# A change to a kernel

A Trainium2 kernel in Tile. Each change is traced through the code before it is run; then its result is given, and at the end why.

## The inputs

From the reference program:

~~~python
D_MODEL = 1024
BATCH = 1
SEQ = 256
DEPTH = 1
ATT_HEADS = 8
ATT_HEAD_DIM = D_MODEL // ATT_HEADS
ATT_WIDTH = ATT_HEADS * ATT_HEAD_DIM
MOBA_BLOCK = 256
MOBA_TOPK = 3
Q_CHUNK = 16
REL_BUCKETS = 32
REL_MAX_DIST = 128
ML_HEADS = 4
ML_HEAD_DIM = D_MODEL // ML_HEADS
ML_WIDTH = ML_HEADS * ML_HEAD_DIM
ML_CHUNK = 64
CONV_WIDTH = 4
EPS = 1e-6
NEG_INF = -1e30
SPLIT = [ATT_WIDTH] * 4 + [ML_WIDTH] * 5 + [ML_HEADS, ML_HEADS] + [D_MODEL, D_MODEL]
D_IN = sum(SPLIT)
SPLIT_IDX = tuple(int(i) for i in np.cumsum(SPLIT)[:-1])
kernel_name = 'moba_mlstm_gated_hybrid'
_drawn_inputs = setup_inputs
def setup_inputs(seed: int = 0) -> dict:
    key = jax.random.key(seed)
    ks = jax.random.split(key, 18)
    f32 = jnp.float32
    def nrm(k, shape, s):
        return jax.random.normal(k, shape, f32) * s
    D = D_MODEL
    return {
        'x': nrm(ks[0], (BATCH, SEQ, D), 1.0),
        'c': nrm(ks[1], (BATCH, D), 1.0),
        'w_ada': nrm(ks[2], (DEPTH, D, 3 * D), 0.5 * D ** -0.5),
        'b_ada': nrm(ks[3], (DEPTH, 3 * D), 0.02),
        'norm_w': 1.0 + nrm(ks[4], (DEPTH, D), 0.02),
        'w_in': nrm(ks[5], (DEPTH, D, D_IN), D ** -0.5),
        'q_norm_w': 1.0 + nrm(ks[6], (DEPTH, ATT_HEAD_DIM), 0.02),
        'k_norm_w': 1.0 + nrm(ks[7], (DEPTH, ATT_HEAD_DIM), 0.02),
        'rel_bias': nrm(ks[8], (REL_BUCKETS, ATT_HEADS), 0.5),
        'conv_w': nrm(ks[9], (DEPTH, CONV_WIDTH, 2 * ML_WIDTH), CONV_WIDTH ** -0.5),
        'conv_b': nrm(ks[10], (DEPTH, 2 * ML_WIDTH), 0.02),
        'b_igate': nrm(ks[11], (DEPTH, ML_HEADS), 0.1),
        'b_fgate': jnp.linspace(3.0, 6.0, ML_HEADS, dtype=f32)[None, :] + nrm(ks[12], (DEPTH, ML_HEADS), 0.1),
        'ml_norm_w': 1.0 + nrm(ks[13], (DEPTH, ML_WIDTH), 0.02),
        'w_att_proj': nrm(ks[14], (DEPTH, ATT_WIDTH, D), ATT_WIDTH ** -0.5),
        'w_ml_proj': nrm(ks[15], (DEPTH, ML_WIDTH, D), ML_WIDTH ** -0.5),
        'w_out': nrm(ks[16], (DEPTH, D, D), D ** -0.5),
    }
def setup_inputs(seed=0):
    import zlib
    import numpy as np
    out = dict(_drawn_inputs(seed))
    spreads = {}
    factors = {'b_ada': 3.751,
     'norm_w': 8.0,
     'q_norm_w': 8.0,
     'k_norm_w': 8.0,
     'rel_bias': 2.821,
     'conv_b': 8.0,
     'b_igate': 8.0,
     'ml_norm_w': 8.0}
    for name, (base, spread) in spreads.items():
        noise = np.random.default_rng([zlib.crc32(name.encode()), seed]).standard_normal(out[name].shape)
        drawn = base * np.exp(spread * noise) if base else spread * noise
        out[name] = __import__('jax').numpy.asarray(drawn.astype(out[name].dtype))
    for name, factor in factors.items():
        out[name] = (out[name] * factor).astype(out[name].dtype)
    return out
~~~

## The kernel

This version passes the check below. Parts that the changes do not touch are left out, as marked.

~~~python
import math
from contextlib import ExitStack
import concourse.bass as bass
import concourse.tile as tile
from concourse import mybir
from concourse._compat import with_exitstack
from concourse.masks import make_identity
F32 = mybir.dt.float32
F32R = mybir.dt.float32r
AF = mybir.ActivationFunctionType
OP = mybir.AluOpType
AX = mybir.AxisListType
D = 1024
S = 256
KT = 8
AH, AD = 8, 128
MH, MD = 4, 256
EPS = 1e-6
NEG = -1e30
BUCKETS = 32
RING, WS_AT = 1152, 80
COL = dict(qa=0, ka=1024, va=2048, za=3072, qm=4096, km=5120, vm=6144, zm=7168, om=8192,
           ig=9216, fg=9220, ga=9224, gm=10248)
D_IN = 11272
P_NW, P_SH, P_SC, P_GT, NPRM = 0, 8, 16, 24, 32
# ... lines 26 to 31 left out
WARM = 1
KX = 248
NR = 1536 + KX + 8
def rel_bucket_starts():
    first, ratio = BUCKETS // 2, math.log(128 / (BUCKETS // 2))
    out = []
    for dist in range(S):
        if dist < first:
            out.append(dist)
        else:
            out.append(min(first + int(math.log(dist / first) / ratio * (BUCKETS - first) + 1e-9),
                           BUCKETS - 1))
    return out
@with_exitstack
def tile_hybrid(ctx: ExitStack, tc: tile.TileContext, x, c, params, params2, rel_t, w_row, ada_mod, ada_gate,
                w_in, w_att_proj, w_ml_proj, w_out, out):
    nc = tc.nc
    PS = bass.MemoryType.PSUM
# ... lines 50 to 55 left out
    consts = ctx.enter_context(tc.tile_pool(name="consts", bufs=1))
    rawp = ctx.enter_context(tc.tile_pool(name="rawp", bufs=6))
    dram = ctx.enter_context(tc.tile_pool(name="dram", bufs=1, space=bass.MemoryType.DRAM))
    ctx.enter_context(tc.manual_schedule())
    ident = consts.tile([128, 128], F32, name="ident")
    ones = consts.tile([128, 128], F32, name="ones")
    prm = consts.tile([128, NPRM], F32, name="prm")
    prm2 = consts.tile([128, NPRM2], F32, name="prm2")
    relT = consts.tile([AH, BUCKETS], F32, name="relT")
    rvec = consts.tile([AH, 384], F32, name="rvec")
    hTh = consts.tile([128, KT, S], F32R, name="hTh")
    hTl = consts.tile([128, KT, S], F32R, name="hTl")
    Ab = consts.tile([128, KT], F32, name="Ab")
    Bb = consts.tile([128, KT], F32, name="Bb")
    b1 = consts.tile([128, KT], F32, name="b1")
    mhalf = consts.tile([128, 16], F32, name="mhalf")
    qns = consts.tile([128, 1], F32, name="qns")
    ssx = consts.tile([128, 2], F32, name="ssx")
    rsx = consts.tile([128, 2], F32, name="rsx")
    rvd = dram.tile([32, AH, 384], F32, name="rvd")
    bgt = prm2[:36, P_G:P_G + 1]
    p1 = ExitStack()
    ph = p1.enter_context(tc.tile_pool(name="ph1", bufs=1, reuse_waits="tile"))
    pp = p1.enter_context(tc.tile_pool(name="ps1", bufs=1, space=PS))
    xt = ph.tile([128, 2, D], F32, name="xt")
    xnT = ph.tile([128, KT, S], F32, name="xnT")
# ... lines 82 to 91 left out
    adat, wrow, wsp, hf = {}, {}, {}, {}
    def load_ada(k):
        t = ph.tile([128, 2, D], F32, name="adat", bufs=4)
        for s in (1, 0):
            nc.sync.dma_start(t[:, s], ada_mod[k, s])
        adat[k] = t
    def load_row(k):
        t = rawp.tile([128, 2048], F32, name="raw")
        for c0, c1 in ((0, 512), (512, NR)) if k < 4 else ((0, NR),):
            nc.sync.dma_start(t[:, c0:c1], w_row[k, :, c0:c1])
        wrow[k] = t
    def modulation(k):
        kc = slice(k, k + 1)
        for s, m, b, r in ((1, prm[:, P_NW + k:P_NW + k + 1], b1[:, kc], Ab), (0, 1.0, prm[:, P_SH + k:P_SH + k + 1], Bb)):
            nc.vector.tensor_tensor_reduce(sq[:, 1], adat[k][:, s], cb, m, b, OP.mult, OP.add, r[:, kc])
    sums = {}
    def modulation_sum(k, s):
        if s:
            sums[k] = ph.tile([128, 2], F32, name="sums", bufs=2)
        nc.vector.tensor_tensor_reduce(sq[:, 1], adat[k][:, s], cb, 1.0, 0.0, OP.mult, OP.add, sums[k][:, s:s + 1])
    def modulation_scale(k):
        kc = slice(k, k + 1)
        nc.scalar.activation(Ab[:, kc], sums[k][:, 1:2], AF.Identity, scale=prm[:, P_NW + k:P_NW + k + 1], bias=b1[:, kc])
    def modulation_shift(k):
        kc = slice(k, k + 1)
        nc.scalar.activation(Bb[:, kc], sums[k][:, 0:1], AF.Identity, bias=prm[:, P_SH + k:P_SH + k + 1])
    def modulate(k, parts="ij"):
        kc = slice(k, k + 1)
        if "i" in parts:
            nc.scalar.activation(hTh[:, k], xnT[:, k], AF.Identity, scale=Ab[:, kc], bias=Bb[:, kc])
        if "j" not in parts:
            return
        hf[k] = ph.tile([128, S], F32, name="hf", bufs=2)
        nc.scalar.activation(hf[k], xnT[:, k], AF.Identity, scale=Ab[:, kc], bias=Bb[:, kc])
    def modulate_low(k):
        nc.vector.tensor_tensor(hTl[:, k], hf[k], hTh[:, k].bitcast(F32), op=OP.subtract)
    def split_hi(k, c0, c1, copy=nc.scalar.copy):
        if k not in wsp:
            wsp[k] = (ph.tile([128, NR], F32R, name="wrh", bufs=3), ph.tile([128, NR], F32R, name="wrl", bufs=3))
        copy(wsp[k][0][:, c0:c1], wrow[k][:, c0:c1])
    def split_low(k, e, c0, c1):
        h, l = wsp[k]
        cs = slice(c0, c1)
        e.tensor_tensor(l[:, cs], wrow[k][:, cs], h[:, cs].bitcast(F32), op=OP.subtract)
    def mm_row(k, ch, passes=(0, 1, 2)):
        h, l = wsp[k]
        n = 512 if ch < 3 else NR - 1536
        cs = slice(ch * 512, ch * 512 + n)
        ops = ((hTh, h), (hTl, h), (hTh, l)) if ch else ((hTh, h), (hTh, l), (hTl, h))
        for i in passes:
            a, b = ops[i]
            for t in range(2):
                nc.tensor.matmul(pm[ch][:, t], a[:, k, t * 128:(t + 1) * 128], b[:, cs],
                                 start=k == 0 and i == 0 and (ch < 3 or t == 0),
                                 stop=k == KT - 1 and i == 2 and (ch < 3 or t == 1), skip_group_check=ch == 3)
    lp = [0]
    def next_loads(n):
        while n and lp[0] < len(P1_LOADS):
            (load_ada if P1_LOADS[lp[0]][0] == "A" else load_row)(int(P1_LOADS[lp[0]][1]))
            lp[0] += 1
            n -= 1
    next_loads(4)
    diag = ph.tile([128, 2, 128], F32, name="diag")
    sq = ph.tile([128, 2, D], F32, name="sq")
    cb = ph.tile([128, D], F32, name="cb")
    pp.tile([128, 512], F32, name="aux1")
    pp.tile([128, 1024], F32, name="pm1")
    pp.tile([128, 512], F32, name="pg")
    pw = pp.tile([128, 2, 512], F32, name="warm", tag="pm0")
    def keep_clock(n):
        for _ in range(n):
            nc.tensor.matmul(pw[:, 0, 0:128], ident, ident, start=True, stop=True)
    keep_clock(WARM)
    pc = [pp.tile([128, 512], F32, name="pc0", tag="pg"), pp.tile([128, D], F32, name="pc1", tag="pm2")]
    for n in range(2):
        nc.tensor.matmul(pc[n][:, 0:512], ones[0:1, :], crow[:, n * 512:(n + 1) * 512], start=True, stop=True)
    def root(t):
        nc.gpsimd.tensor_tensor(rsx[:, t:t + 1], ssx[:, t:t + 1], mhalf[:, 0:1], op=OP.pow)
    nc.vector.tensor_tensor_reduce(sq[:, 0], xt[:, 0], xt[:, 0], 1.0 / D, EPS, OP.mult, OP.add, ssx[:, 0:1])
    root(0)
    nc.scalar.activation(sq[:, 1], xt[:, 1], AF.Square, scale=1.0 / 32, accum_out=ssx[:, 1:2])
    nc.gpsimd.tensor_scalar(ssx[:, 1:2], ssx[:, 1:2], EPS, None, op0=OP.add)
    root(1)
    for n in range(2):
        nc.vector.tensor_copy(cb[:, n * 512:(n + 1) * 512], pc[n][:, 0:512])
    nc.vector.scalar_tensor_tensor(b1, prm[:, P_SC:P_SC + 8], 1.0, prm[:, P_NW:P_NW + 8], op0=OP.add, op1=OP.mult)
    for t in range(2):
        nc.scalar.activation(diag[:, t], ident, AF.Copy, scale=rsx[:, t:t + 1])
    xps = {}
    def x_transposes(kp):
        pa = pp.tile([128, 2, 256], F32, name="xps", tag=("pm1", "aux1", "pg", "aux1")[kp])
        for t in range(2):
            for kk in range(2):
                k = 2 * kp + kk
                o, v = pa[:, kk, t * 128:(t + 1) * 128], xt[:, t, k * 128:(k + 1) * 128]
                nc.tensor.matmul(o, v, diag[:, t], start=t == 0 and kk == 0, stop=t == 1 and kk == 1,
                                 skip_group_check=True)
        xps[kp] = pa
    def x_copy(kp):
        nc.scalar.copy(xnT[:, 2 * kp:2 * kp + 2, :], xps[kp])
    pm = [None, None, None, None]
    def open_banks(last):
        if last:
            pm[3] = pp.tile([128, 2, NR - 1536], F32, name="pg")
        for i in () if last else (0, 1, 2):
            pm[i] = pp.tile([128, 2, 512], F32, name=f"pm{i}", tag=f"pm{i}")
    def some(*what):
        return lambda k: [mm_row(k, ch, (i,)) for ch, i in what]
    def rel_prep(part):
        bk = rel_bucket_starts()
        for b in range(8 * part, 8 * part + 8):
            ds_ = [d for d in range(S) if bk[d] == b]
            m0, m1 = 255 - max(ds_), 255 - min(ds_) + 1
            nc.gpsimd.tensor_copy(rvec[:, m0:m1], relT[:, b:b + 1].to_broadcast([AH, m1 - m0]))
    def late_params():
        nc.sync.dma_start(prm2, params2)
    def q_scale():
        nc.vector.tensor_scalar(qns, prm2[:, P_QN:P_QN + 1], AD ** -0.5, None, op0=OP.mult)
    def rel_write():
        nc.sync.dma_start(rvd.rearrange("b h m -> h b m"), rvec[:, None, :].to_broadcast([AH, 32, 384]))
    for step in P1_STEPS:
        op, k = step[0], int(step[1])
        if op == "L":
            next_loads(k)
        else:
            dict(C=modulation, H=modulate, R=rel_prep, K=keep_clock, T=x_transposes, t=x_copy, B=open_banks,
                 w=lambda k: split_hi(k, 0, 512), x=lambda k: split_hi(k, 512, 1024), y=lambda k: split_hi(k, 1024, NR),
                 U=lambda k: split_low(k, nc.vector, 0, 512), z=lambda k: split_low(k, nc.vector, 512, 1024),
# ... lines 220 to 222 left out
                 P=lambda k: mm_row(k, 0), Q=lambda k: mm_row(k, 1, (0, 1)), q=lambda k: mm_row(k, 1, (2,)),
                 N=lambda k: mm_row(k, 2), M=lambda k: mm_row(k, 3),
                 n=some((2, 0), (2, 1), (3, 0), (3, 1)), m=some((2, 2), (3, 2)),
                 e=some((0, 0), (0, 1), (0, 2), (1, 0), (1, 1), (1, 2), (2, 0), (2, 1), (3, 0), (3, 1), (2, 2), (3, 2))
                 )[op](k)
    chunks = []
    def seg(kind, src, c0, name, stat=None):
        for hf in range(2):
            chunks.append(dict(kind=kind, src=src, c0=c0, half=hf, n=512, name=name, stat=stat))
    chunks.append(dict(kind="tok", src=win, c0=COL["ka"] + KX, half=1, n=512 - KX, name="ka", stat=None))
    seg("tok", win, COL["va"], "va")
    seg("ws", win, COL["za"], "za")
    seg("ws", win, COL["qm"], "qm")
    seg("ws", win, COL["km"], "km")
    seg("ws", watt, 0, "att", "ya")
    seg("tok", win, COL["zm"], "zm")
    seg("tok", win, COL["vm"], "vm")
    seg("tok", win, COL["om"], "om")
    seg("ws", win, COL["ga"], "ga")
    seg("ws", win, COL["gm"], "gm")
    seg("ws", wml, 0, "ml", "ym")
    seg("tok", wout, 0, "out", "y")
    NCH = len(chunks)
    NG = 4 * NCH
    C = {}
    for i, ch in enumerate(chunks):
        C[ch["name"], ch["half"]] = i
    def done(name, half):
        return 4 * (C[name, half] + 1)
    loads = []
    raw_of = {}
    last_use = {}
    def add_load(fn):
        loads.append(fn)
        return len(loads) - 1
    def raw_tile():
        return rawp.tile([128, 2048], F32, name="raw")
    rawt = {}
    def mk_single(c0, n, q):
        def f():
            t = raw_tile()
            v = t.rearrange("p (k n) -> p k n", k=4)
            nc.sync.dma_start(v[:, :, 0:n], win[:, 4 * q:4 * q + 4, c0:c0 + n])
            return v
        return f
    def mk_pair(src, c0, kp):
        def f():
            t = raw_tile()
            v = t.rearrange("p (k n) -> p k n", k=2)
            nc.sync.dma_start(v, src[:, 2 * kp:2 * kp + 2, c0:c0 + 1024])
            return v
        return f
    NSINGLE = 3
    GSEG = ("att", "zm", "vm", "om")
    gate_loads = []
    for i, ch in enumerate(chunks):
        if i < NSINGLE:
            for q in range(2):
                li = add_load(mk_single(ch["c0"] + 512 * ch["half"], ch["n"], q))
                for g in (2 * q, 2 * q + 1):
                    raw_of[4 * i + g] = (li, slice(2 * (g % 2), 2 * (g % 2) + 2), slice(0, ch["n"]))
                last_use[li] = 4 * i + 2 * q + 1
        elif ch["half"] == 0:
            if ch["name"] in GSEG:
                gate_loads.append(add_load(mk_pair(ada_gate, 0, len(gate_loads))))
            for kp in range(4):
                li = add_load(mk_pair(ch["src"], ch["c0"], kp))
                for hf in range(2):
                    raw_of[4 * (i + hf) + kp] = (li, slice(0, 2), slice(hf * 512, hf * 512 + 512))
                last_use[li] = 4 * (i + 1) + kp
    xload = add_load(lambda: None)
    issued = [0]
    def issue(n):
        while issued[0] < min(n, len(loads) - 1):
            rawt[issued[0]] = loads[issued[0]]()
            issued[0] += 1
    issue(2)
# ... lines 300 to 304 left out
    hl = ctx.enter_context(tc.tile_pool(name="hl", bufs=1, reuse_waits="tile"))
    ps = ctx.enter_context(tc.tile_pool(name="ps", bufs=1, space=PS, reuse_waits="tile"))
    SL = {}
    FREE = {'s2': 112, 's1': 96, 's4': 48}
    def free(tag):
        if tag in FREE:
            hl.tile([128, FREE.pop(tag)], F32, name="free_" + tag, bufs=1)
    def slot(tag, shape, dt, name):
        free(tag)
        return hl.tile(shape, dt, name=name, tag=tag, bufs=1)
    def aux(shape):
        return ps.tile(shape, F32, name="aux", bufs=4)
    whl = {}
    HB = 5
    pool_lo = set()
    for nm in ("qm", "km"):
        for hf in range(2):
            pool_lo.update((done(nm, hf) + 3, done(nm, hf) + 4))
    def split(g, between=()):
        li, ks, cs = raw_of[g]
        w = rawt[li][:, ks, cs]
        n = chunks[g // 4]["n"]
        at0 = WS_AT if chunks[g // 4]["kind"] == "ws" else 0
        h = hl.tile([128, RING], F32R, name="wh", bufs=HB)[:, at0:at0 + 1024].rearrange("p (k n) -> p k n", k=2)[:, :, 0:n]
        l = hl.tile([128, RING], F32R, name="wl", bufs=HB)[:, at0:at0 + 1024].rearrange("p (k n) -> p k n", k=2)[:, :, 0:n]
        nc.scalar.copy(h, w)
        for fn, a in between:
            fn(*a)
        e = nc.gpsimd if g in pool_lo else nc.vector
        e.tensor_tensor(l, w, h.bitcast(F32), op=OP.subtract)
        whl[g] = (h, l)
    hooks, hooks_between = {}, {}
    def at(step, fn, *a):
        hooks.setdefault(step, []).append((fn, a))
    def between(step, fn, *a):
        hooks_between.setdefault(step, []).append((fn, a))
    T = {}
    def qk_evac(ps_t, which, half, c0=0, n=512):
        if which + "t" not in T:
            T[which + "t"] = slot("s0" if which == "q" else "s1", [128, 2, 2, 512], F32, which + "t")
            T[which + "T"] = slot("s2" if which == "q" else "s3", [128, AH, S], F32, which + "T")
        nc.scalar.copy(T[which + "t"][:, half, :, c0:c0 + n], ps_t[:, :, 0:n])
    def qk_ms(which, half):
        sqt = hl.tile([128, 2, 512], F32, name="sqt", tag="scr", bufs=2)
        nc.scalar.activation(sqt, T[which + "t"][:, half], AF.Square)
        ms = hl.tile([128, 8], F32, name="ms", bufs=4)
        nc.vector.tensor_reduce(ms, sqt.rearrange("p t (h d) -> p (t h) d", d=AD), axis=AX.X, op=OP.add)
        nc.gpsimd.tensor_scalar(ms, ms, 1.0 / AD, EPS, op0=OP.mult, op1=OP.add)
        nc.gpsimd.tensor_tensor(ms, ms, mhalf[:, 0:8], op=OP.pow)
        T["ms", which, half] = ms
    def qk_norm(which, half):
        v = T[which + "t"][:, half].rearrange("p t (h d) -> p (t h) d", d=AD)
        nc.vector.tensor_tensor(v, v, T["ms", which, half].unsqueeze(2).to_broadcast([128, 8, AD]), op=OP.mult)
    def qk_T(which, half):
        tok, dst = T[which + "t"], T[which + "T"]
        sc = qns if which == "q" else prm2[:, P_KN:P_KN + 1]
        for h0 in (4 * half, 4 * half + 2):
            pa = aux([128, 2, 256])
            for hh in range(2):
                for t in range(2):
                    nc.tensor.transpose(pa[:, hh, t * 128:(t + 1) * 128],
                                        tok[:, half, t, (h0 % 4 + hh) * 128:(h0 % 4 + hh + 1) * 128], ident)
            nc.scalar.activation(dst[:, h0:h0 + 2, :], pa, AF.Copy, scale=sc)
    def bias_read():
        L = 384
        Tb = slot("bias", [128, AH, S], F32, "Tb")
        for a in range(4):
            src = bass.AP(tensor=rvd.tensor, offset=rvd.offset + 127 - 32 * a,
                          ap=[[AH * L - 1, 32], [L, AH], [1, S]])
            nc.sync.dma_start(Tb[32 * a:32 * a + 32], src)
        T["Tb"] = Tb
    f = slice(32, 36)
    def gates_evac():
        gt = hl.tile([128, 2, 2, 32], F32, name="gt")
        nc.gpsimd.memset(gt, 0.0)
        nc.scalar.copy(gt[:, :, :, 0:4], pm[3][:, :, KX:KX + 8].rearrange("p t (g h) -> p t g h", g=2))
        T["gt"] = gt.rearrange("p t g h -> p t (g h)")
    def gates_0():
        G = slot("s6", [36, 8, S], F32, "G")
        T["G"] = G
        pa = aux([36, S])
        for t in range(2):
            nc.tensor.transpose(pa[:, t * 128:(t + 1) * 128], T["gt"][:, t, 0:36], ident)
        nc.scalar.activation(G[f, 0], pa[f], AF.Identity, bias=bgt[f])
        nc.scalar.activation(G[0:4, 0], pa[0:4], AF.Identity, bias=bgt[0:4])
    def gates_1():
        G = T["G"]
        nc.scalar.activation(G[f, 1], G[f, 0], AF.Abs)
        nc.scalar.activation(G[f, 1], G[f, 1], AF.Exp, scale=-1.0)
        nc.gpsimd.memset(G[0:4, 2], 0.0)
        nc.gpsimd.tensor_scalar(G[f, 2], G[f, 1], 1.0, None, op0=OP.add)
        nc.gpsimd.tensor_scalar(G[f, 4], G[f, 2], -1.0, None, op0=OP.add)
        nc.gpsimd.tensor_tensor(G[f, 4], G[f, 4], G[f, 1], op=OP.subtract)
        nc.gpsimd.tensor_scalar(G[f, 5], G[f, 0], 0.0, None, op0=OP.min)
    def gates_2():
        G = T["G"]
        nc.scalar.activation(G[f, 3], G[f, 2], AF.Ln)
    def gates_3():
        G = T["G"]
        nc.vector.reciprocal(G[f, 2], G[f, 2])
        nc.gpsimd.tensor_tensor(G[f, 4], G[f, 4], G[f, 2], op=OP.mult)
        nc.gpsimd.tensor_tensor(G[f, 3], G[f, 3], G[f, 4], op=OP.subtract)
        nc.gpsimd.tensor_tensor(G[f, 5], G[f, 5], G[f, 3], op=OP.subtract)
    def gates_copy():
        G = T["G"]
        nc.scalar.copy(G[0:4, 1], G[f, 5])
    def gates_4():
        G = T["G"]
        nc.vector.tensor_tensor_scan(G[0:4, 3], G[0:4, 1], G[0:4, 2], 0.0, op0=OP.add, op1=OP.add)
        GE = hl.tile([36, S], F32, name="GE")
        T["GE"] = GE
        nc.gpsimd.memset(GE, 0.0)
        nc.vector.tensor_tensor(GE[0:4], G[0:4, 0], G[0:4, 3], op=OP.subtract)
        nc.vector.tensor_tensor_scan(G[0:4, 4], GE[0:4], GE[0:4], 0.0, op0=OP.max, op1=OP.max)
    def gates_5():
        G = T["G"]
        nc.vector.tensor_scalar(G[0:4, 5], G[0:4, 4], -1.0, None, op0=OP.mult)
        nc.vector.tensor_tensor(G[0:4, 6], G[0:4, 3], G[0:4, 4], op=OP.add)
        nc.scalar.activation(T["GE"][32:36], G[0:4, 6], AF.Exp, scale=-1.0)
        T["md"] = dram.tile([4, S], F32, name="md")
        nc.sync.dma_start(T["md"], G[0:4, 5])
    def gates_6():
        NM = hl.tile([128, MH, 384], F32, name="NM")
        T["NM"] = NM
        md = T["md"]
        nc.sync.dma_start(NM[:, :, 0:S], bass.AP(tensor=md.tensor, offset=md.offset,
                                                 ap=[[0, 128], [S, MH], [1, S]]))
    def gates_7():
        NM = T["NM"]
        nc.gpsimd.tensor_copy(NM[:, :, 256:384], NM[:, :, 128:256])
        for c0 in (0, 256):
            nc.gpsimd.affine_select(NM[:, :, c0:c0 + 128], NM[:, :, c0:c0 + 128], pattern=[[0, MH], [1, 128]],
                                    compare_op=OP.is_ge, fill=NEG, base=0, channel_multiplier=-1)
    def gates_T():
        pa = aux([128, 2, 64])
        for t in range(2):
            nc.tensor.transpose(pa[:, t, 0:36], T["GE"][:, t * 128:(t + 1) * 128], ident[:36, :36])
        gc = hl.tile([128, 2, 36], F32, name="gc")
        nc.vector.tensor_copy(gc, pa[:, :, 0:36])
        T["gc"] = gc
    def gates_D():
        DT = T["NM"]
        for h in range(MH):
            nc.scalar.activation(DT[:, h, 0:256], DT[:, h, 0:256], AF.Exp, bias=T["gc"][:, 0, h:h + 1])
            nc.scalar.activation(DT[:, h, 256:384], DT[:, h, 256:384], AF.Exp, bias=T["gc"][:, 1, h:h + 1])
    def att_qk(h):
# ... lines 451 to 456 left out
        P = hl.tile([128, 384], F32, name="P", bufs=3)
        st = hl.tile([128, 4], F32, name="st", bufs=3)
# ... lines 459 to 463 left out
    def att_exp(h):
        P, st = T["P", h]
        nc.scalar.activation(P[:, 0:256], P[:, 0:256], AF.Exp, scale=-1.0, bias=st[:, 0:1], accum_out=st[:, 2:3])
        nc.scalar.activation(P[:, 256:384], P[:, 256:384], AF.Exp, scale=-1.0, bias=st[:, 1:2],
                             accum_out=st[:, 3:4])
    def att_norm(h):
        P, st = T["P", h]
        nc.vector.reciprocal(st[:, 2:4], st[:, 2:4])
        nc.vector.tensor_scalar(P[:, 0:256], P[:, 0:256], st[:, 2:3], None, op0=OP.mult)
        nc.vector.tensor_scalar(P[:, 256:384], P[:, 256:384], st[:, 3:4], None, op0=OP.mult)
    def att_PT(h):
        P = T["P", h][0]
        pa = aux([128, 384])
        nc.tensor.transpose(pa[:, 0:128], P[:, 256:384], ident)
        nc.tensor.transpose(pa[:, 128:256], P[:, 0:128], ident)
        nc.tensor.transpose(pa[:, 256:384], P[:, 128:256], ident)
        nc.scalar.copy(T["PT"][:, h], pa)
    def att_av(h0):
# ... lines 482 to 485 left out
        pa = aux([128, 2, 256])
# ... lines 487 to 492 left out
        yf = hl.tile([128, 2, 256], F32, name="yf", tag="scr", bufs=2)
        hs = slice(h0, h0 + 2)
# ... lines 495 to 497 left out
    def ev_va(pt, half):
        if half == 0:
            T["va"] = slot("s4", [128, 2, D], F32, "vat")
        nc.scalar.copy(T["va"][:, :, half * 512:half * 512 + 512], pt)
    def ev_za(pt, half):
        if half == 0:
            T["za"] = slot("s0", [128, AH, S], F32, "zat")
        nc.scalar.activation(T["za"][:, 4 * half:4 * half + 4], pt, AF.Silu)
    def conv(pt, half, nm, q):
        if nm not in T:
            T[nm] = slot("s3" if nm == "qm" else "s0", [128, KT, S], F32, nm + "T")
        base = (0 if nm == "qm" else 8) + 4 * half
        ii = (2 * q, 2 * q + 1)
        def col(r):
            return prm2[:, r:r + 1]
# ... lines 513 to 515 left out
        for j in (2, 1, 0):
            sh = 3 - j
            for i in ii:
                d = T[nm][:, 4 * half + i, sh:]
                nc.vector.scalar_tensor_tensor(d, pt[:, i, :S - sh], col(P_CW + 16 * j + base + i), d,
                                               op0=OP.mult, op1=OP.add)
    def conv_silu(half, nm, q):
        d = T[nm][:, 4 * half + 2 * q:4 * half + 2 * q + 2]
        nc.scalar.activation(d, d, AF.Silu)
    def ev_att(pt, half):
        if half == 0:
            T["att"] = slot("s4", [128, KT, S], F32, "attT")
        nc.scalar.copy(T["att"][:, 4 * half:4 * half + 4], pt)
    def ev_zm(pt, half):
        if half == 0:
            T["zm"] = slot("s1", [128, 2, D], F32, "zmt")
        nc.scalar.activation(T["zm"][:, :, half * 512:half * 512 + 512], pt, AF.Silu)
    def ev_vm(pt, half):
        if half == 0:
            T["vm"] = slot("s0", [128, 2, MH, MD + 2], F32R, "vaug")
            T["vml"] = slot("s6", [128, 2, MH, MD], F32R, "vml")
            nc.gpsimd.tensor_copy(T["vm"][:, :, :, MD:MD + 2],
                                  ones[:, 0:16].rearrange("p (t h n) -> p t h n", t=2, h=MH))
        v, hs = pt.rearrange("p t (h d) -> p t h d", d=MD), slice(2 * half, 2 * half + 2)
        nc.scalar.copy(T["vm"][:, :, hs, 0:MD], v)
        nc.vector.tensor_tensor(T["vml"][:, :, hs], v, T["vm"][:, :, hs, 0:MD].bitcast(F32), op=OP.subtract)
    def ev_om(pt, half):
        if half == 0:
            T["om"] = slot("s2", [128, 2, D], F32, "omt")
        nc.scalar.activation(T["om"][:, :, half * 512:half * 512 + 512], pt, AF.Sigmoid)
    def ev_ga(pt, half):
        if half == 0:
            T["ga"] = slot("s5", [128, KT, S], F32, "gat")
        v = T["ga"][:, 4 * half:4 * half + 4]
        nc.scalar.activation(v, pt, AF.Sigmoid)
        nc.gpsimd.tensor_tensor(v, v, T["att"][:, 4 * half:4 * half + 4], op=OP.mult)
    def ev_gm(pt, half):
        if half == 0:
            T["gm"] = slot("s1", [128, KT, S], F32, "gmt")
        nc.scalar.activation(T["gm"][:, 4 * half:4 * half + 4], pt, AF.Sigmoid)
    def ev_ml(pt, half):
        if half == 0:
            T["yh"], T["yl"] = hTh, hTl
        for q in range(2):
            ks = slice(4 * half + 2 * q, 4 * half + 2 * q + 2)
            yf = hl.tile([128, 2, 256], F32, name="yf", tag="scr", bufs=2)
            nc.vector.tensor_tensor(yf, pt[:, 2 * q:2 * q + 2], T["gm"][:, ks], op=OP.mult)
            nc.vector.tensor_tensor(yf, yf, T["ga"][:, ks], op=OP.add)
            nc.scalar.copy(T["yh"][:, ks], yf)
            nc.vector.tensor_tensor(T["yl"][:, ks], yf, T["yh"][:, ks].bitcast(F32), op=OP.subtract)
    def ml_scores(h):
        qm, km = T["qm"], T["km"]
        pa = aux([128, 384])
# ... lines 569 to 575 left out
        if "SDh" not in T:
            SD = slot("s5", [128, 2, MH, 384], F32R, "SD")
# ... lines 578 to 580 left out
    def ml_num(h):
        SDh, SDl, vm, vml, so = T["SDh"], T["SDl"], T["vm"], T["vml"], T["om"]
        if "den" not in T:
            T["den"] = hl.tile([128, 2, MH], F32, name="den")
            T["ssq"] = hl.tile([128, 2, MH], F32, name="ssq")
        for t in range(2):
# ... lines 587 to 595 left out
            sqm = hl.tile([128, MD], F32, name="sqm", bufs=2)
            nc.scalar.activation(sqm, u, AF.Square, accum_out=T["ssq"][:, t, h:h + 1])
    def ml_y(hp):
        hs = slice(2 * hp, 2 * hp + 2)
        so, sz = T["om"], T["zm"]
        em = T["gc"][:, :, 32 + 2 * hp:34 + 2 * hp]
        r = hl.tile([128, 2, 2], F32, name="r", bufs=2)
        f = hl.tile([128, 2, 2], F32, name="f", bufs=2)
# ... lines 604 to 610 left out
        for t in range(2):
            for hh in range(2):
                h = 2 * hp + hh
                u = so[:, t, h * MD:(h + 1) * MD]
                nc.vector.scalar_tensor_tensor(u, u, f[:, t, hh:hh + 1], sz[:, t, h * MD:(h + 1) * MD],
                                               op0=OP.mult, op1=OP.mult)
    def ml_T(kp):
        if kp == 0:
            T["ymh"] = slot("s0", [128, KT, S], F32R, "ymh")
            T["yml"] = slot("s3", [128, KT, S], F32R, "yml")
        pa = aux([128, 2, 256])
        for kk in range(2):
            for t in range(2):
                k = 2 * kp + kk
                nc.tensor.transpose(pa[:, kk, t * 128:(t + 1) * 128], T["om"][:, t, k * 128:(k + 1) * 128], ident)
        for kk in range(2):
            k = 2 * kp + kk
            wcol = prm2[:, P_ML + k:P_ML + k + 1]
            nc.scalar.activation(T["ymh"][:, k], pa[:, kk], AF.Copy, scale=wcol)
            nc.vector.scalar_tensor_tensor(T["yml"][:, k], pa[:, kk], wcol, T["ymh"][:, k].bitcast(F32),
                                           op0=OP.mult, op1=OP.subtract)
    def gate_init():
        T["cb"] = slot("bias", [128, D], F32, "cbg")
        T["gcol"] = hl.tile([128, KT], F32, name="gcol")
        nc.scalar.dma_start(T["cb"], bass.AP(tensor=c.tensor, offset=c.offset, ap=[[0, 128], [1, D]]))
    def gate_acc(j):
        w = rawt[gate_loads[j // 2]][:, j % 2]
        nc.vector.tensor_tensor_reduce(w, w, T["cb"], 1.0, prm[:, P_GT + j:P_GT + j + 1], OP.mult, OP.add,
                                       T["gcol"][:, j:j + 1])
    def gate_write():
        T["gd"] = dram.tile([KT, 128], F32, name="gd")
        nc.sync.dma_start(T["gd"].rearrange("k p -> p k"), T["gcol"])
    def gate_read():
        gd = T["gd"]
        T["gateb"] = slot("s4", [128, D], F32, "gateb")
        nc.sync.dma_start(T["gateb"], bass.AP(tensor=gd.tensor, offset=gd.offset, ap=[[0, 128], [1, D]]))
    def load_x():
        t = raw_tile()
        T["x"] = t.rearrange("p (t d) -> p t d", t=2)
        nc.sync.dma_start(T["x"], x2)
    def ev_out(pt, c0, n, t):
        cs = slice(c0, c0 + n)
        o = hl.tile([128, n], F32, name="o", tag="scr", bufs=2)
        nc.vector.tensor_tensor(o, pt, T["gateb"][:, cs], op=OP.mult)
        nc.vector.tensor_tensor(o, o, T["x"][:, t, cs], op=OP.add)
        nc.sync.dma_start(o2[:, t, cs], o)
    EV = dict(va=ev_va, za=ev_za, att=ev_att,
              zm=ev_zm, vm=ev_vm, om=ev_om, ga=ev_ga, gm=ev_gm, ml=ev_ml)
    at(0, q_scale)
    at(0, qk_evac, pm[2], "k", 0)
# ... lines 661 to 679 left out
    for step, fn in ((5, gates_1), (8, gates_2), (10, gates_3), (12, gates_copy), (13, gates_4), (15, gates_5),
                     (17, gates_6), (17, gates_T), (18, gates_7), (21, gates_D)):
        at(step, fn)
    for nm in ("qm", "km"):
        for hf in range(2):
            s = done(nm, hf)
            for q in range(2):
                at(s + q, lambda i, *a: conv(mmt[i], *a), C[nm, hf], hf, nm, q)
                at(s + q + 1, conv_silu, hf, nm, q)
    for q in range(2):
        at(done("za", 0) + 1 + q, att_av, 2 * q)
        at(done("za", 1) + 1 + q, att_av, 4 + 2 * q)
    s = done("km", 0)
    at(s + 3, ml_scores, 0)
    at(s + 4, ml_scores, 1)
    s = done("km", 1)
    at(s + 3, ml_scores, 2)
    at(s + 4, ml_scores, 3)
    at(4 * C["att", 0] - 10, gate_init)
    gate_left = {}
    for q, nm in enumerate(GSEG):
        s = 4 * C[nm, 0] - 4
        at(s, gate_acc, 2 * q)
        at(s + 1, gate_acc, 2 * q + 1)
        gate_left[s + 1] = gate_loads[q]
    at(4 * C["ga", 0], gate_write)
    at(4 * C["gm", 0] + 4, gate_read)
    for hp in range(2):
        s = done("om", hp)
        at(s + 1, ml_num, 2 * hp)
        at(s + 2, ml_num, 2 * hp + 1)
        at(s + 3, ml_y, hp)
        at(s + 7, ml_T, 2 * hp)
        at(s + 8, ml_T, 2 * hp + 1)
    A = HB - 1
    cons = {}
    for li, g in last_use.items():
        cons.setdefault(g, []).append(li)
    consumed = set()
    mmt = {}
    def pump():
        n = 0
        while n in consumed:
            n += 1
        issue(n + 6)
    ps.tile([128, 512], F32, name="aux", bufs=4)
    early = {1: [(qk_evac, (pm[0], "q", 0))], 3: [(qk_evac, (pm[1], "q", 1)), (qk_ms, ("q", 0))]}
    stat = dict(ya=("yah", "yal"), ym=("ymh", "yml"), y=("yh", "yl"))
    for g in range(A):
        split(g)
        for fn, a in early.get(g, []):
            fn(*a)
        consumed.update(li for li in cons.get(g, []) if li not in gate_loads)
    pump()
    for g in range(NG):
        ci, kp = divmod(g, 4)
        ch = chunks[ci]
        if g + A < NG:
            split(g + A, hooks_between.get(g, []))
            consumed.update(li for li in cons.get(g + A, []) if li not in gate_loads)
        if kp == 0:
            if ci > 0:
                pc = chunks[ci - 1]
                if pc["name"] == "ka":
                    qk_evac(mmt[ci - 1], "k", 1, KX, 512 - KX)
                    qk_ms("k", 1)
                elif pc["name"] in EV:
                    EV[pc["name"]](mmt[ci - 1], pc["half"])
                elif pc["name"] == "out":
                    for t in range(2):
                        ev_out(mmt[ci - 1][:, t], pc["half"] * 512, 512, t)
            sh = [128, 2, 512] if ch["kind"] == "tok" else [128, 4, 256]
            if ci < NCH - 1:
                mmt[ci] = ps.tile(sh, F32, name="mm", bufs=2)
        for fn, a in hooks.get(g, []):
            fn(*a)
        if g in gate_left:
            consumed.add(gate_left[g])
        pump()
        if g == NG - 8:
            load_x()
        sh_, sl_ = (hTh, hTl) if ch["stat"] is None else (T[stat[ch["stat"]][0]], T[stat[ch["stat"]][1]])
        wh, wl = whl[g]
        if ci == NCH - 1:
            continue
        for kk in range(2):
            k = 2 * kp + kk
            first, last = k == 0, k == KT - 1
            if ch["kind"] == "tok":
                for t in range(2):
                    a, b = sh_[:, k, t * 128:(t + 1) * 128], sl_[:, k, t * 128:(t + 1) * 128]
                    o = mmt[ci][:, t, 0:ch["n"]]
                    nc.tensor.matmul(o, a, wh[:, kk], start=first, stop=False)
                    nc.tensor.matmul(o, a, wl[:, kk], start=False, stop=False)
                    nc.tensor.matmul(o, b, wh[:, kk], start=False, stop=last)
            else:
                for i in range(4):
                    cs = slice(i * 128, (i + 1) * 128)
                    o = mmt[ci][:, i]
                    nc.tensor.matmul(o, wh[:, kk, cs], sh_[:, k], start=first and i % 2 == 0, stop=False,
                                     skip_group_check=True)
                    nc.tensor.matmul(o, wh[:, kk, cs], sl_[:, k], start=False, stop=False, skip_group_check=True)
                    nc.tensor.matmul(o, wl[:, kk, cs], sh_[:, k], start=False, stop=last and i % 2 == 1,
                                     skip_group_check=True)
    ci = NCH - 1
    for t, c0, n in ((0, 0, 512), (1, 0, 256), (1, 256, 256)):
        pt = ps.tile([128, n], F32, name="mm", bufs=2)
        for k in range(KT):
            wh, wl = whl[4 * ci + k // 2]
            wh, wl = wh[:, k % 2, c0:c0 + n], wl[:, k % 2, c0:c0 + n]
            a, b = T["yh"][:, k, t * 128:(t + 1) * 128], T["yl"][:, k, t * 128:(t + 1) * 128]
            nc.tensor.matmul(pt, a, wh, start=k == 0, stop=False)
            nc.tensor.matmul(pt, a, wl, start=False, stop=False)
            nc.tensor.matmul(pt, b, wh, start=False, stop=k == KT - 1)
        ev_out(pt, 512 + c0, n, t)
_OUTS = [((1, 256, 1024), 'float32')]
def _lay_out(x, c, w_ada, b_ada, norm_w, w_in, q_norm_w, k_norm_w, rel_bias, conv_w, conv_b, b_igate, b_fgate,
             ml_norm_w, w_att_proj, w_ml_proj, w_out):
    import numpy as np
    params = np.zeros((128, NPRM), x.dtype)
    params2 = np.zeros((128, NPRM2), x.dtype)
    for p, col, a in ((params, P_NW, norm_w), (params, P_SH, b_ada), (params2, P_CB, conv_b),
                      (params2, P_ML, ml_norm_w), (params2, P_QN, q_norm_w), (params2, P_KN, k_norm_w),
                      (params2, P_CW, conv_w)):
        a = a.reshape(-1, 128).T
        p[:, col:col + a.shape[1]] = a
    params2[0:4, P_G] = b_igate[0]
    params2[32:36, P_G] = b_fgate[0]
    w_row = np.concatenate([w_in[0, :, :1536 + KX], w_in[0, :, COL["ig"]:COL["ig"] + 8]], axis=1).reshape(KT, 128, NR)
    ada_mod = w_ada[0, :, :2 * D].reshape(D, 2, KT, 128).transpose(2, 1, 3, 0)
    ada_gate = w_ada[0, :, 2 * D:].reshape(D, KT, 128).transpose(2, 1, 0)
    return dict(x=x, c=c.reshape(1, D), params=params, params2=params2, rel_t=rel_bias.T, w_row=w_row, ada_mod=ada_mod, ada_gate=ada_gate,
                w_in=w_in, w_att_proj=w_att_proj, w_ml_proj=w_ml_proj, w_out=w_out)
def kernel(**inputs):
    import numpy as _np
    import concourse.bacc as _bacc
    import concourse.tile as _tile
    from concourse import mybir as _mybir
    from concourse.bass_utils import run_bass_kernel_spmd as _run
    nc = _bacc.Bacc("TRN2", target_bir_lowering=False, num_devices=1)
    arrays, args = {}, []
    for name, a in _lay_out(**{k: _np.asarray(v) for k, v in inputs.items()}).items():
        a = _np.ascontiguousarray(a)
        arrays[f"in_{name}_dram"] = a
        args.append(nc.dram_tensor(f"in_{name}_dram", a.shape, _mybir.dt.from_np(a.dtype), kind="ExternalInput").ap())
    for i, (shape, dtype) in enumerate(_OUTS):
        dt = _mybir.dt.from_np(_np.dtype(dtype))
        args.append(nc.dram_tensor(f"out_{i}_dram", shape, dt, kind="ExternalOutput").ap())
    with _tile.TileContext(nc) as tc:
        tile_hybrid(tc, *args)
    r = _run(nc, [arrays], core_ids=[0])
    return r.results[0]["out_0_dram"]
~~~

## The check

Each version is built for the chip and then run in the instruction-level simulator with its race detector on. The run must end, and the outputs must be finite and agree with the reference within bounds. A version can fail by a data race, a semaphore race, a deadlock, NaN or inf, wrong values, a read of memory that it has not written, or a refusal by the build. The simulator fills memory that was never written with NaN and refuses most reads of bytes that still belong to an earlier tile. Tile gives a tile its slot at its first write; tiles of one tag take their slots in the order in which the code first writes them, while other ready work may be reordered; a deadlock over slots is found when the kernel is built.

## Change 1, to the kernel above

~~~diff
--- before.py
+++ after.py
@@ -226,7 +226,11 @@
                  e=some((0, 0), (0, 1), (0, 2), (1, 0), (1, 1), (1, 2), (2, 0), (2, 1), (3, 0), (3, 1), (2, 2), (3, 2))
                  )[op](k)
     chunks = []
+    STRASSEN = ('zm', 'vm', 'om')
     def seg(kind, src, c0, name, stat=None):
+        if name in STRASSEN:
+            chunks.append(dict(kind="str", src=src, c0=c0, half=0, n=512, name=name, stat=stat))
+            return
         for hf in range(2):
             chunks.append(dict(kind=kind, src=src, c0=c0, half=hf, n=512, name=name, stat=stat))
     chunks.append(dict(kind="tok", src=win, c0=COL["ka"] + KX, half=1, n=512 - KX, name="ka", stat=None))
@@ -243,12 +247,18 @@
     seg("ws", wml, 0, "ml", "ym")
     seg("tok", wout, 0, "out", "y")
     NCH = len(chunks)
-    NG = 4 * NCH
-    C = {}
+    C, step0, owner = {}, [], []
     for i, ch in enumerate(chunks):
         C[ch["name"], ch["half"]] = i
+        step0.append(len(owner))
+        owner.extend([i] * (14 if ch["kind"] == "str" else 4))
+    NG = len(owner)
+    for nm in STRASSEN:
+        C[nm, 1] = C[nm, 0]
+    def start(name, half=0):
+        return step0[C[name, half]]
     def done(name, half):
-        return 4 * (C[name, half] + 1)
+        return step0[C[name, half]] + (14 if name in STRASSEN else 4)
     loads = []
     raw_of = {}
     last_use = {}
@@ -272,24 +282,35 @@
             nc.sync.dma_start(v, src[:, 2 * kp:2 * kp + 2, c0:c0 + 1024])
             return v
         return f
+    def mk_quarter(src, c0, r, h):
+        def f():
+            v = raw_tile().rearrange("p (k n) -> p k n", k=4)
+            nc.sync.dma_start(v, src[:, 4 * r:4 * r + 4, c0 + 512 * h:c0 + 512 * h + 512])
+            return v
+        return f
     NSINGLE = 3
-    GSEG = ("att", "zm", "vm", "om")
+    GSEG = ("gm", "gm", "ml", "ml")
     gate_loads = []
+    blocks = {}
     for i, ch in enumerate(chunks):
         if i < NSINGLE:
             for q in range(2):
                 li = add_load(mk_single(ch["c0"] + 512 * ch["half"], ch["n"], q))
                 for g in (2 * q, 2 * q + 1):
-                    raw_of[4 * i + g] = (li, slice(2 * (g % 2), 2 * (g % 2) + 2), slice(0, ch["n"]))
-                last_use[li] = 4 * i + 2 * q + 1
+                    raw_of[step0[i] + g] = (li, slice(2 * (g % 2), 2 * (g % 2) + 2), slice(0, ch["n"]))
+                last_use[li] = step0[i] + 2 * q + 1
+        elif ch["kind"] == "str":
+            for r, h, last in ((0, 0, 7), (0, 1, 3), (1, 1, 13), (1, 0, 11)):
+                blocks[ch["name"], r, h] = li = add_load(mk_quarter(ch["src"], ch["c0"], r, h))
+                last_use[li] = step0[i] + last
         elif ch["half"] == 0:
-            if ch["name"] in GSEG:
+            for _ in range(GSEG.count(ch["name"])):
                 gate_loads.append(add_load(mk_pair(ada_gate, 0, len(gate_loads))))
             for kp in range(4):
                 li = add_load(mk_pair(ch["src"], ch["c0"], kp))
                 for hf in range(2):
-                    raw_of[4 * (i + hf) + kp] = (li, slice(0, 2), slice(hf * 512, hf * 512 + 512))
-                last_use[li] = 4 * (i + 1) + kp
+                    raw_of[step0[i + hf] + kp] = (li, slice(0, 2), slice(hf * 512, hf * 512 + 512))
+                last_use[li] = step0[i + 1] + kp
     xload = add_load(lambda: None)
     issued = [0]
     def issue(n):
@@ -321,10 +342,15 @@
         for hf in range(2):
             pool_lo.update((done(nm, hf) + 3, done(nm, hf) + 4))
     def split(g, between=()):
-        li, ks, cs = raw_of[g]
-        w = rawt[li][:, ks, cs]
-        n = chunks[g // 4]["n"]
-        at0 = WS_AT if chunks[g // 4]["kind"] == "ws" else 0
+        ch = chunks[owner[g]]
+        if ch["kind"] == "str":
+            j = g - step0[owner[g]]
+            w = form(ch["name"], j // 2)[:, 2 * (j % 2):2 * (j % 2) + 2]
+        else:
+            li, ks, cs = raw_of[g]
+            w = rawt[li][:, ks, cs]
+        n = ch["n"]
+        at0 = WS_AT if ch["kind"] == "ws" else 0
         h = hl.tile([128, RING], F32R, name="wh", bufs=HB)[:, at0:at0 + 1024].rearrange("p (k n) -> p k n", k=2)[:, :, 0:n]
         l = hl.tile([128, RING], F32R, name="wl", bufs=HB)[:, at0:at0 + 1024].rearrange("p (k n) -> p k n", k=2)[:, :, 0:n]
         nc.scalar.copy(h, w)
@@ -339,6 +365,83 @@
     def between(step, fn, *a):
         hooks_between.setdefault(step, []).append((fn, a))
     T = {}
+    def block(name, r, h):
+        return rawt[blocks[name, r, h]]
+    def form(name, p):
+        if p == 4:
+            return T["t1", name]
+        return block(name, *((0, 0), (0, 1), (1, 0), (0, 0), None, (1, 0), (1, 1))[p])
+    def sum_forms(name, which, u):
+        us = slice(2 * u, 2 * u + 2)
+        if which == 1 and u == 0:
+            T["t1", name] = slot("bias", [128, 4, 512], F32, "t1")
+        o, a, b = {1: (None, (0, 0), (0, 1)), 3: ((0, 1), (0, 1), (1, 1)), 2: ((0, 0), None, (1, 1)),
+                   4: ((1, 0), (0, 0), (1, 0))}[which]
+        o, a, b = ((T["t1", name] if i is None else block(name, *i))[:, us] for i in (o, a, b))
+        nc.gpsimd.tensor_tensor(o, a, b, op=OP.add)
+    def left_sums():
+        Sh = hl.tile([128, 64 + 4 * 512], F32R, name="Sh")[:, 64:].rearrange("p (s k m) -> p s k m", s=4, k=4)
+        Sl = hl.tile([128, 4 * 512], F32R, name="Sl").rearrange("p (s k m) -> p s k m", s=4, k=4)
+        r = slot("bias", [128, 4, 4, 128], F32, "lsum")
+        q = [(slice(4 * (i % 2), 4 * (i % 2) + 4), slice(128 * (i // 2), 128 * (i // 2) + 128)) for i in range(4)]
+        for i in range(4):
+            nc.gpsimd.tensor_tensor(r[:, i], hTh[:, q[i][0], q[i][1]].bitcast(F32), hTl[:, q[i][0], q[i][1]].bitcast(F32),
+                                    op=OP.add)
+        nc.gpsimd.tensor_tensor(r[:, 3], r[:, 2], r[:, 3], op=OP.subtract)
+        nc.gpsimd.tensor_tensor(r[:, 2], r[:, 0], r[:, 2], op=OP.subtract)
+        nc.gpsimd.tensor_tensor(r[:, 0], r[:, 3], r[:, 0], op=OP.subtract)
+        nc.gpsimd.tensor_tensor(r[:, 1], r[:, 1], r[:, 0], op=OP.add)
+        T["Sh"], T["Sl"], T["lsum"] = Sh, Sl, r
+    def left_split(i):
+        nc.scalar.copy(T["Sh"][:, i], T["lsum"][:, i])
+        nc.gpsimd.tensor_tensor(T["Sl"][:, i], T["lsum"][:, i], T["Sh"][:, i].bitcast(F32), op=OP.subtract)
+    def left(p, k):
+        i = (None, 2, None, 0, 3, None, 1)[p]
+        if i is not None:
+            return T["Sh"][:, i, k], T["Sl"][:, i, k]
+        k, t = ((k, 0), None, (4 + k, 0), None, None, (4 + k, 1))[p]
+        return hTh[:, k, t * 128:(t + 1) * 128], hTl[:, k, t * 128:(t + 1) * 128]
+    def str_evac(ci, p):
+        ch, (ba, bb) = chunks[ci], mmt[ci]
+        put = PIECE[ch["name"]]
+        if p == 0:
+            T["pa"] = hl.tile([128, 2, 512], F32, name="pa", tag="scr", bufs=2)
+            nc.scalar.copy(T["pa"][:, 0], ba[:, 0])
+        elif p == 1:
+            nc.vector.tensor_tensor(T["pa"][:, 1], ba[:, 1], T["pa"][:, 0], op=OP.add)
+        elif p == 2:
+            put(ba[:, 0], 0, 0)
+        elif p == 3:
+            T["pu"] = hl.tile([128, 2, 512], F32, name="pu", tag="scr", bufs=2)
+            for i in (1, 0):
+                nc.vector.tensor_tensor(T["pu"][:, i], bb[:, 1], T["pa"][:, i], op=OP.add)
+        elif p == 4:
+            nc.vector.tensor_tensor(T["pu"][:, 1], bb[:, 0], T["pu"][:, 1], op=OP.subtract)
+            put(T["pu"][:, 1], 1, 1)
+        elif p == 5:
+            nc.vector.tensor_tensor(T["pa"][:, 0], ba[:, 1], T["pu"][:, 0], op=OP.add)
+            put(T["pa"][:, 0], 1, 0)
+        else:
+            nc.vector.tensor_tensor(T["pu"][:, 0], bb[:, 0], T["pu"][:, 0], op=OP.subtract)
+            put(T["pu"][:, 0], 0, 1)
+    def put_zm(v, t, h):
+        if "zm" not in T:
+            T["zm"] = slot("s1", [128, 2, D], F32, "zmt")
+        nc.scalar.activation(T["zm"][:, t, h * 512:h * 512 + 512], v, AF.Silu)
+    def put_om(v, t, h):
+        if "om" not in T:
+            T["om"] = slot("s2", [128, 2, D], F32, "omt")
+        nc.scalar.activation(T["om"][:, t, h * 512:h * 512 + 512], v, AF.Sigmoid)
+    def put_vm(v, t, h):
+        if "vm" not in T:
+            T["vm"] = slot("s0", [128, 2, MH, MD + 2], F32R, "vaug")
+            T["vml"] = slot("s6", [128, 2, MH, MD], F32R, "vml")
+            nc.gpsimd.tensor_copy(T["vm"][:, :, :, MD:MD + 2],
+                                  ones[:, 0:16].rearrange("p (t h n) -> p t h n", t=2, h=MH))
+        v, hs = v.rearrange("p (h d) -> p h d", d=MD), slice(2 * h, 2 * h + 2)
+        nc.scalar.copy(T["vm"][:, t, hs, 0:MD], v)
+        nc.vector.tensor_tensor(T["vml"][:, t, hs], v, T["vm"][:, t, hs, 0:MD].bitcast(F32), op=OP.subtract)
+    PIECE = dict(zm=put_zm, om=put_om, vm=put_vm)
     def qk_evac(ps_t, which, half, c0=0, n=512):
         if which + "t" not in T:
             T[which + "t"] = slot("s0" if which == "q" else "s1", [128, 2, 2, 512], F32, which + "t")
@@ -695,17 +798,24 @@
     s = done("km", 1)
     at(s + 3, ml_scores, 2)
     at(s + 4, ml_scores, 3)
-    at(4 * C["att", 0] - 10, gate_init)
+    at(start("ga"), gate_init)
     gate_left = {}
     for q, nm in enumerate(GSEG):
-        s = 4 * C[nm, 0] - 4
+        s = start(nm) - 4 + 2 * (q % 2)
         at(s, gate_acc, 2 * q)
         at(s + 1, gate_acc, 2 * q + 1)
         gate_left[s + 1] = gate_loads[q]
-    at(4 * C["ga", 0], gate_write)
-    at(4 * C["gm", 0] + 4, gate_read)
+    at(start("ml"), gate_write)
+    at(start("ml") + 2, gate_read)
+    at(start("att"), left_sums)
+    for i, j in enumerate((2, 0, 3, 1)):
+        at(start("att") + 1 + i, left_split, j)
+    for nm in STRASSEN:
+        s = start(nm)
+        for w, u, g in ((1, 0, -7), (1, 1, -6), (3, 0, -5), (3, 1, -5), (2, 0, -4), (2, 1, -3), (4, 0, 0), (4, 1, 1)):
+            at(s + g, sum_forms, nm, w, u)
     for hp in range(2):
-        s = done("om", hp)
+        s = done("om", hp) + (4 * hp if "om" in STRASSEN else 0)
         at(s + 1, ml_num, 2 * hp)
         at(s + 2, ml_num, 2 * hp + 1)
         at(s + 3, ml_y, hp)
@@ -732,8 +842,11 @@
         consumed.update(li for li in cons.get(g, []) if li not in gate_loads)
     pump()
     for g in range(NG):
-        ci, kp = divmod(g, 4)
+        ci = owner[g]
+        kp = g - step0[ci]
         ch = chunks[ci]
+        if ch["kind"] == "str" and kp and kp % 2 == 0:
+            str_evac(ci, kp // 2 - 1)
         if g + A < NG:
             split(g + A, hooks_between.get(g, []))
             consumed.update(li for li in cons.get(g + A, []) if li not in gate_loads)
@@ -743,13 +856,17 @@
                 if pc["name"] == "ka":
                     qk_evac(mmt[ci - 1], "k", 1, KX, 512 - KX)
                     qk_ms("k", 1)
+                elif pc["kind"] == "str":
+                    str_evac(ci - 1, 6)
                 elif pc["name"] in EV:
                     EV[pc["name"]](mmt[ci - 1], pc["half"])
                 elif pc["name"] == "out":
                     for t in range(2):
                         ev_out(mmt[ci - 1][:, t], pc["half"] * 512, 512, t)
-            sh = [128, 2, 512] if ch["kind"] == "tok" else [128, 4, 256]
-            if ci < NCH - 1:
+            sh = [128, 4, 256] if ch["kind"] == "ws" else [128, 2, 512]
+            if ch["kind"] == "str":
+                mmt[ci] = [ps.tile(sh, F32, name="mm", bufs=2) for _ in range(2)]
+            elif ci < NCH - 1:
                 mmt[ci] = ps.tile(sh, F32, name="mm", bufs=2)
         for fn, a in hooks.get(g, []):
             fn(*a)
@@ -761,6 +878,16 @@
         sh_, sl_ = (hTh, hTl) if ch["stat"] is None else (T[stat[ch["stat"]][0]], T[stat[ch["stat"]][1]])
         wh, wl = whl[g]
         if ci == NCH - 1:
+            continue
+        if ch["kind"] == "str":
+            p, ba, bb = kp // 2, *mmt[ci]
+            o = (ba[:, 0], ba[:, 1], ba[:, 0], bb[:, 1], bb[:, 0], ba[:, 1], bb[:, 0])[p]
+            for kk in range(2):
+                k = 2 * (kp % 2) + kk
+                a, b = left(p, k)
+                nc.tensor.matmul(o, a, wh[:, kk], start=k == 0 and p in (0, 1, 3, 4), stop=False, skip_group_check=True)
+                nc.tensor.matmul(o, a, wl[:, kk], start=False, stop=False, skip_group_check=True)
+                nc.tensor.matmul(o, b, wh[:, kk], start=False, stop=k == 3, skip_group_check=True)
             continue
         for kk in range(2):
             k = 2 * kp + kk
@@ -785,7 +912,7 @@
     for t, c0, n in ((0, 0, 512), (1, 0, 256), (1, 256, 256)):
         pt = ps.tile([128, n], F32, name="mm", bufs=2)
         for k in range(KT):
-            wh, wl = whl[4 * ci + k // 2]
+            wh, wl = whl[step0[ci] + k // 2]
             wh, wl = wh[:, k % 2, c0:c0 + n], wl[:, k % 2, c0:c0 + n]
             a, b = T["yh"][:, k, t * 128:(t + 1) * 128], T["yl"][:, k, t * 128:(t + 1) * 128]
             nc.tensor.matmul(pt, a, wh, start=k == 0, stop=False)
@@ -816,7 +943,7 @@
     import concourse.tile as _tile
     from concourse import mybir as _mybir
     from concourse.bass_utils import run_bass_kernel_spmd as _run
-    nc = _bacc.Bacc("TRN2", target_bir_lowering=False, num_devices=1)
+    nc = _bacc.Bacc("TRN2", target_bir_lowering=False, num_devices=1, dynamic_dma_scratch_size=2048)
     arrays, args = {}, []
     for name, a in _lay_out(**{k: _np.asarray(v) for k, v in inputs.items()}).items():
         a = _np.ascontiguousarray(a)
~~~

### Trace

1. The diff in order.
- `STRASSEN` and `seg`: zm, vm, om become one chunk of kind "str" each.
- `C, step0, owner`: 14 steps per "str" chunk, 4 for the others; `NG = len(owner)`; `start`, `done` redefined.
- `mk_quarter`, `blocks`, `last_use`: four raw tiles [128,4,512] per "str" chunk. `GSEG` moves the gate loads to gm and ml.
- `split`: takes `form(...)` for "str".
- New functions: `sum_forms` (tile t1, tag "bias"), `left_sums` (Sh, Sl, and lsum in tag "bias"), `left_split`, `left`, `str_evac` (tag "scr"), `put_*` (s1, s2, s0, s6).
- Hooks: gate_init, gate_acc, gate_write, gate_read moved; left_sums, left_split, sum_forms added; om's second half 4 steps later.
- Main loop: `str_evac` calls, two "mm" tiles per "str" chunk, the seven-product matmuls; the final index uses `step0`.
- `dynamic_dma_scratch_size=2048`.

2. Step numbers. ka 0, va 4 and 8, za 12 and 16, qm 20 and 24, km 28 and 32, att 36 and 40, zm 44, vm 58, om 72, ga 86 and 90, gm 94 and 98, ml 102 and 106, out 110 and 114, NG 118.

3. Is the algebra right? `left_sums` gives r3=A21-A22, r2=A11-A21, r0=A21-A22-A11, r1=A12+A21-A22-A11. The weight forms are T1=B11+B12, T3=B12+B22, T2=T1+B22, T4=T2+B21. Products: P0=A11·B11, P1=r2·T3, P2=A12·B21, P3=r0·T2, P4=r3·T1, P5=A22·T4, P6=r1·B22.
P0+P1+P3 = A21·B11 - A22·T2, so P4 minus it is A21·B12+A22·B22, put at (1,1). Adding P5 instead gives A21·B11+A22·B21, put at (1,0). P4+P6-P3-P0 is A11·B12+A12·B22, put at (0,1). P0+P2 goes to (0,0). All four quarters are right.

4. PSUM. Each half of a [128,2,512] fp32 tile is one bank. `start=k == 0 and p in (0, 1, 3, 4)` opens ba0, ba1, bb1, bb0 once each; P2, P5 and P6 add to set bits. The Trainium skill's PSUM page says the bits stay until the next first_mm over that bank, and that a synchronised mid-group read is allowed. P0 is read at kp 2 before P2 at kp 4, P1 at kp 4 before P5 at kp 10, P4 at kp 10 before P6 at kp 12. Every DVE operation takes at most one PSUM input; GpSimd takes none. This closes.

5. In-place weight forms. Split of j runs at s+j-4, before that step's hooks. B11 is split at s-4 and s-3; `sum_forms` 2 overwrites each half in the hook just after. T1 is formed at s-7 and s-6, before form 3 changes (0,1) at s-5. B21 is split at s and s+1, form 4 follows. T3 is split at s-2 and s-1; T2 at s+2 and s+3. The values are right.

6. Are the raw loads issued when indexed? zm holds loads 22 to 25. At step 36 load 18 is consumed, so issue(25) brings loads through 24; hook 37 needs 22 and 23, hook 39 needs 24; load 25 comes at 37. vm: 26 and 27 issued at 39, 28 and 29 at 47, needed from 51. om: 30 and 31 at 53, 32 and 33 at 61, needed from 65. The gate loads 38 and 39 are issued at step 81 and read from 90; 44 at 91, 45 at 93, read from 98. No missing key, no ring slot taken from a live tile.

7. "mm" and "scr". At 44 and 58 the previous chunk is evacuated before both "mm" tiles are taken, so two buffers serve. pa and pu alternate over the two "scr" slots and both are finished by the next chunk's first pa.

8. Space. Sh is 2112*4 = 8448 B and Sl 8192 B, 16640 B in all; the scratch gives back 14336 B if it was 16 KiB, net growth 2304 B. Several tiles lie in omitted lines, so the exact total cannot be formed. All printed DMAs are issued from sync or scalar, which need no SWDGE ring.

9. The tag "bias", one buffer. Its tiles: Tb, lsum, t1 of zm, t1 of vm, t1 of om, cbg. lsum is written at `at(start("att"), left_sums)`, step 36. Its readers come from `at(start("att") + 1 + i, left_split, j)`: steps 37, 38, 39, 40. t1 of zm is first written by `sum_forms(zm, 1, 0)` at 44-7 = 37. Is lsum finished by then? At 37 only `left_split(2)` has run; quarters 0, 3 and 1 are still to be read.

10. Following that. The first write of t1 is `nc.gpsimd.tensor_tensor(o, a, b, op=OP.add)` on Pool and needs lsum's slot. lsum is released only after all its accessors, among them `nc.gpsimd.tensor_tensor(T["Sl"][:, i], T["lsum"][:, i], ...)` at 38, 39 and 40, also on Pool and later in its written order. The kernel runs under `tc.manual_schedule()`. With Pool kept in written order, t1 waits for work queued behind itself: a cycle. Moving the later subtractions ahead of the t1 write would escape it.

11. The later "bias" users: t1 of zm is last split at 49, the next t1 starts at 51; vm's at 63 against 65; om's at 77 against cbg at 86. These close, so step 37 is the only overlap on this tag.

12. Tag s5. The 4-step delay puts `ml_num(2)` and `ml_num(3)` at 91 and 92, reading SDh and SDl; the lines that bind them are omitted, but SD takes slot s5. gat, also s5, is first written in `ev_ga` at step 90 on ScalarE. That is a second slot taken in code before its last reader. The matmul side runs on another engine, so per-engine order alone need not close a cycle; strict trace order would.

13. Remaining slots: zmt is last read at 93 and gmt starts at 98; vaug is read until 92 and ymh starts at 93; att is read until 94 and gateb starts at 104; `gate_write` at 102 follows the last gate_acc at 101.

14. Weighing. Arithmetic, accumulation and load issue all hold. The slot inversion at step 37 holds both ends on one engine, and slot handling makes it a wait rather than an overwrite. The expected result is a slot deadlock found at the build, with s5 as a further candidate. The doubt is whether scheduling may pull the left_split subtractions forward.

Verdict before the run: it deadlocks (chance of passing: 20 in 100).

### Result

The version deadlocked.

~~~text
DeadlockException: Deadlock detected!
Tile t1_1972 (needed by I-1973, InstTensorTensor from kernel.py::381) is waiting for a slot of tag 'bias' of pool 'hl' (bufs=1); all of that tag's slots are held by lsum_1922.
Tile raw_2244 (needed by I-2245, InstDMACopy from kernel.py::288) is waiting for a slot of tag 'raw' (without tag= or offset=, a tile's tag is its name) of pool 'rawp' (bufs=6); all of that tag's slots are held by raw_1702, raw_1732, raw_1931, raw_1974, raw_2008, raw_2050.
If the tiles on a line above must be live at the same time, raise bufs= for their tag or give some of them another tag.
  line 955, in kernel: with _tile.TileContext(nc) as tc:
~~~

## Trying a fix

Steps 9 and 10 found it: t1_1972 (I-1973, line 381) is step 37's write, and lsum_1922 holds 'bias'. raw_2244 (line 288), load 28 at step 47, follows: loads 22 to 27 hold its ring. Step 12's s5 inversion is the same slip and is mended too.

~~~diff
--- before.py
+++ after.py
@@ -810,5 +810,5 @@
     at(start("att"), left_sums)
     for i, j in enumerate((2, 0, 3, 1)):
-        at(start("att") + 1 + i, left_split, j)
+        at(start("att") + i // 2, left_split, j)
     for nm in STRASSEN:
         s = start(nm)
@@ -816,5 +816,5 @@
             at(s + g, sum_forms, nm, w, u)
     for hp in range(2):
-        s = done("om", hp) + (4 * hp if "om" in STRASSEN else 0)
+        s = done("om", hp) + (hp if "om" in STRASSEN else 0)
         at(s + 1, ml_num, 2 * hp)
         at(s + 2, ml_num, 2 * hp + 1)
~~~

The four splits now run at 36, 36, 37 and 37, registered before the first sum_forms, so every lsum reader precedes t1 on Pool. ml_num 2 and 3 move to 88 and 89, ahead of gat at 90. The moved hooks allocate no extra tile. The remaining risks are the space total, which rests partly on left-out lines, and a later fault that the deadlock hid. Chance of passing: 77 in 100.

The patched version passed the check.

The run confirms that the patched order builds and passes; it was not run on a chip. The patch cures the fault for the check and spreads the four splits over two steps rather than four. "Step 12's s5 inversion is the same slip" is not shown: the order in the code is inverted there too, but gat's write is on ScalarE and the readers, in left-out lines, are likely on TensorE, so no cycle need close. That hunk cuts om's delay to one step; no run tested it alone.

## Why change 1 failed

A tile takes its slot at its first write and waits until the holder is released; the stated check and the message give this rule. That Pool keeps written order is inferred from `manual_schedule` and the message. Before the change, no printed tile but Tb and cbg used "bias", and `gate_init`, at step 26, was the only later writer there.

On a chip. The build stops while the instructions are being ordered, so no program exists and nothing reaches a chip.

The trace in hindsight. The forecast was right, and steps 9 and 10 decided it. One number in step 6 is false: load 26 is issued at step 38, when load 20 is consumed, and only load 27 at 39. Nothing turns on it, since vm's blocks are needed from 51. Recounting gives the same step numbers (118 in all), the same issue points for the other loads that step 6 names, and the same algebra. Step 12's s5 doubt leaned on left-out lines of `ml_num` and `ml_scores`. The message names no s5 tile, and the patched version moves both calls to 88 and 89, before `ev_ga` at 90, so its pass does not settle that doubt. Step 11's "only overlap" leaves out Tb, whose readers all stand in left-out lines; the message shows lsum holding the slot, so Tb had been released by then. Step 8's space total could not be formed, and the pass closes it.

To carry over. When a change adds tiles to a tag, or moves their users, under a manual schedule, turn the hook offsets into step numbers. Check that no access of the tile that holds a slot waits behind the first write of the tile that takes the slot next, on the same engine or through the waits of other engines. A reader that comes later in the code on another engine need not deadlock.
